# A change to a kernel

A Trainium2 kernel in Tile for eight cores. Each change is traced through the code before it is run; then its result is given, and at the end why.

## The inputs

From the reference program:

~~~python
D_MODEL = 1024
BATCH = 1
SEQ = 512
DEPTH = 2
CHUNK = 64
N_MIXERS = 2
N_CONV_LAYERS = (DEPTH + 1) // 2
N_SSD_LAYERS = DEPTH // 2
N_MOD = 6
EPS = 1e-6
SC_WIDTH = 3
M_EXPAND = 2
M_D_INNER = M_EXPAND * D_MODEL
M_HEAD_DIM = 64
M_N_HEADS = M_D_INNER // M_HEAD_DIM
M_N_GROUPS = 8
M_HEADS_PER_GROUP = M_N_HEADS // M_N_GROUPS
M_D_STATE = 128
M_CONV_WIDTH = 4
M_CONV_DIM = M_D_INNER + 2 * M_N_GROUPS * M_D_STATE
M_IN_DIM = M_D_INNER + M_CONV_DIM + M_N_HEADS
SSD_CHUNK = CHUNK
D_FF = -(-8 * D_MODEL // (3 * 256)) * 256
kernel_name = "hybrid_shortconv_ssd_streaming_trunk"
_drawn_inputs = setup_float32
def setup_float32(seed: int = 0) -> dict:
    key = jax.random.key(0)
    ks = jax.random.split(key, 20)
    f32 = jnp.float32
    nrm = lambda k, shape, scale: jax.random.normal(k, shape, f32) * scale
    dt_init = jnp.exp(jax.random.uniform(ks[11], (N_SSD_LAYERS, M_N_HEADS), f32,
                                         np.log(1e-3), np.log(1e-1)))
    return {
        "x": nrm(ks[0], (BATCH, SEQ, D_MODEL), 1.0),
        "c": nrm(ks[1], (BATCH, D_MODEL), 1.0),
        "ada_w": nrm(ks[2], (D_MODEL, DEPTH * N_MOD * D_MODEL), 0.5 * D_MODEL ** -0.5),
        "ada_b": nrm(ks[3], (DEPTH * N_MOD * D_MODEL,), 0.02),
        "norm_g": 1.0 + nrm(ks[4], (DEPTH, 4, D_MODEL), 0.02),
        "a_w_in": nrm(ks[5], (N_CONV_LAYERS, D_MODEL, 3 * D_MODEL), D_MODEL ** -0.5),
        "a_conv_w": nrm(ks[6], (N_CONV_LAYERS, SC_WIDTH, D_MODEL), SC_WIDTH ** -0.5),
        "a_w_out": nrm(ks[7], (N_CONV_LAYERS, D_MODEL, D_MODEL), D_MODEL ** -0.5),
        "m_w_in": nrm(ks[8], (N_SSD_LAYERS, D_MODEL, M_IN_DIM), D_MODEL ** -0.5),
        "m_conv_w": nrm(ks[9], (N_SSD_LAYERS, M_CONV_WIDTH, M_CONV_DIM), M_CONV_WIDTH ** -0.5),
        "m_conv_b": nrm(ks[10], (N_SSD_LAYERS, M_CONV_DIM), 0.02),
        "m_dt_bias": dt_init + jnp.log(-jnp.expm1(-dt_init)),
        "m_a_log": jnp.log(jax.random.uniform(ks[12], (N_SSD_LAYERS, M_N_HEADS), f32, 1.0, 16.0)),
        "m_d": 1.0 + nrm(ks[13], (N_SSD_LAYERS, M_N_HEADS), 0.1),
        "m_norm_g": 1.0 + nrm(ks[14], (N_SSD_LAYERS, M_D_INNER), 0.02),
        "m_w_out": nrm(ks[15], (N_SSD_LAYERS, M_D_INNER, D_MODEL), M_D_INNER ** -0.5),
        "f_w_in": nrm(ks[16], (DEPTH, D_MODEL, 2 * D_FF), D_MODEL ** -0.5),
        "f_w_out": nrm(ks[17], (DEPTH, D_FF, D_MODEL), D_FF ** -0.5),
    }
def setup_float32(seed=0):
    import zlib
    import numpy as np
    out = dict(_drawn_inputs(seed))
    spreads = {}
    factors = {'norm_g': 2.715, 'm_conv_b': 8.0, 'm_d': 28.264, 'm_norm_g': 42.831}
    for name, (base, spread) in spreads.items():
        noise = np.random.default_rng([zlib.crc32(name.encode()), seed]).standard_normal(out[name].shape)
        drawn = base * np.exp(spread * noise) if base else spread * noise
        out[name] = __import__('jax').numpy.asarray(drawn.astype(out[name].dtype))
    for name, factor in factors.items():
        out[name] = (out[name] * factor).astype(out[name].dtype)
    return out
def setup_inputs():
    return {k: jnp.asarray(v).astype(jnp.bfloat16) for k, v in setup_float32(0).items()}
~~~

## The kernel

This version passes the check below. Parts that the changes do not touch are left out, as marked.

~~~python
from concourse import mybir, bass
F32 = mybir.dt.float32
BF = mybir.dt.bfloat16
I32 = mybir.dt.int32
ALU = mybir.AluOpType
ACTF = mybir.ActivationFunctionType
AX = mybir.AxisListType
G8 = [list(range(8))]
ET = mybir.EngineType
CORES = ("core_a", "core_b", "hbm")
P = 128
T = 512
NPC = 2
PT = T // NPC
ST = PT // 8
CH = 128
NCH = PT // CH
FF = 352
EPS = 1e-6
def input_shard_spec():
    return {
        "c": (None, CORES),
        "ada_w": (CORES, None),
        "a_conv_w": (None, None, CORES),
        "a_w_out": (None, CORES, None),
        "m_dt_bias": (None, CORES),
        "m_a_log": (None, CORES),
        "m_d": (None, CORES),
        "m_norm_g": (None, CORES),
        "m_w_out": (None, CORES, None),
        "f_w_out": (None, CORES, None),
    }
class Op:
    def __init__(self, eng, dur, fn, lat, banks, ready, idx):
        self.eng, self.dur, self.fn, self.lat, self.banks, self.ready, self.idx = eng, dur, fn, lat, banks, ready, idx
        self.preds, self.succs, self.tail, self.uses = {}, [], 0.0, []
class Bank:
    def __init__(self):
        self.left, self.end, self.id = 0, 0.0, None
class Plan:
    def __init__(self):
        self.ops, self.writer, self.readers = [], {}, {}
    def op(self, eng, dur, rd, wr, fn, lat=0.0, banks=(), ready=0.0):
        o = Op(eng, dur, fn, lat, banks, ready, len(self.ops))
        self.ops.append(o)
        def dep(p, raw):
            if p is o:
                return
            d = 0.16 if p.eng != eng else (0.13 if raw and eng != "PE" else 0.0)
            if raw:
                d += p.lat
            o.preds[p] = max(o.preds.get(p, 0.0), d)
        for k in rd:
            if k in self.writer:
                dep(self.writer[k], True)
        for k in wr:
            if k in self.writer:
                dep(self.writer[k], True)
            for r in self.readers.get(k, ()):
                dep(r, False)
        for k in rd:
            self.readers.setdefault(k, []).append(o)
        for k in wr:
            self.writer[k] = o
            self.readers[k] = []
        for k in set(list(rd) + list(wr)):
            if isinstance(k, Bank):
                o.uses.append(k)
                k.left += 1
        return o
    def run(self, start, nbanks, busy, window=0.25):
        for o in self.ops:
            for p in o.preds:
                p.succs.append(o)
        for o in reversed(self.ops):
            o.tail = o.dur + max([s.preds[o] + s.tail for s in o.succs], default=0.0)
        wait = {o: len(o.preds) for o in self.ops}
        ready = {o: max(o.ready, start) for o in self.ops}
        cand = [o for o in self.ops if not wait[o]]
        free = {"PE": start, "ACT": start, "DVE": start, "POOL": start, "SP": start}
        pool = [(busy.get(i, start), i) for i in range(nbanks)]
        placed = 0
        while cand:
            best = None
            starts = []
            for o in cand:
                s = max(ready[o], free[o.eng])
                if o.banks:
                    if len(pool) < len(o.banks):
                        continue
                    pool.sort()
                    s = max(s, pool[len(o.banks) - 1][0])
                starts.append((s, o))
            assert starts, "no PSUM bank"
            s0, o0 = min(starts, key=lambda x: (x[0], -x[1].tail))
            s, o = max(((s, o) for s, o in starts if o.eng == o0.eng and s <= s0 + window), key=lambda x: (x[1].tail, -x[0]))
            cand.remove(o)
            for b in o.banks:
                b.id = pool.pop(0)[1]
            end = s + o.dur
            free[o.eng] = end
            o.fn()
            placed += 1
            for b in o.uses:
                b.left -= 1
                b.end = max(b.end, end)
                if not b.left:
                    pool.append((b.end + 0.16, b.id))
            for n in o.succs:
                ready[n] = max(ready[n], end + n.preds[o])
                wait[n] -= 1
                if not wait[n]:
                    cand.append(n)
        assert placed == len(self.ops), "cycle"
def kernel(tc, ins, outs):
    from contextlib import ExitStack
    nc = tc.nc
    out = outs[0]
    V, A, PE, PL, SP = nc.vector, nc.scalar, nc.tensor, nc.gpsimd, nc.sync
    with ExitStack() as es:
        es.enter_context(nc.allow_low_precision("bf16 matmul operands"))
        es.enter_context(nc.allow_non_contiguous_dma("small vectors"))
        const = es.enter_context(tc.tile_pool(name="const", bufs=1))
        wp = es.enter_context(tc.tile_pool(name="w", bufs=1))
        big = es.enter_context(tc.tile_pool(name="big", bufs=1))
        wk = es.enter_context(tc.tile_pool(name="wk", bufs=1))
        psum = es.enter_context(tc.tile_pool(name="psum", bufs=1, space=bass.MemoryType.PSUM))
        pbank = [psum.tile([P, 512], F32, name=f"bank{i}") for i in range(8)]
        def bank(i, dt=F32):
            return pbank[i][:] if dt == F32 else pbank[i][:].bitcast(dt)
        cvec = const.tile([P, 1], BF, name="cvec")
        v1 = const.tile([96, P], BF, name="v1")
        v2 = const.tile([96, P], BF, name="v2")
        with tc.manual_schedule(engines={ET.Activation}):
            A.dma_start(out=cvec[:], in_=ins["c"][0, :].rearrange("(p o) -> p o", o=1))
            A.preload_act_table_set("natural_log_exp_and_others")
            A.dma_start(out=v1[:], in_=ins["ada_b"][:].rearrange("(j q) -> j q", q=P))
            A.dma_start(out=v2[0:64, :], in_=ins["norm_g"][:, :, :].rearrange("i n (f q) -> (i n f) q", q=P))
            A.dma_start(out=v2[64:67, :], in_=ins["a_conv_w"][0, :, :])
        pid = SP.partition_id()
        queue = []
        depth = [4]
        mixing = [False]
        def load(out, in_):
            i = SP.dma_start(out=out, in_=in_)
            if len(queue) >= depth[0]:
                tc.add_manual_dep(i.ins, queue[-depth[0]].ins.name,
                                  mybir.DependencyInfo(mybir.DependencyClass.Sync, mybir.DependencyReason.DATA),
                                  reason="short load queue")
            queue.append(i)
            if mixing[0]:
                issue_small()
        smalls = []
        def small(out, in_):
            smalls.append((out, in_))
        def issue_small():
            if smalls:
                o, i = smalls.pop(0)
                SP.dma_start(out=o, in_=i)
        for k in range(2):
            small(v2[67 + 4 * k:71 + 4 * k, :],
                         ins["m_conv_w"][0, :, bass.ds(pid * 256 + k * P, P)])
        for k in range(2):
            small(v2[75 + 4 * k:79 + 4 * k, :],
                         ins["m_conv_w"][0, :, bass.ds(pid * P + 2048 + 1024 * k, P)])
        small(v2[83:85, :], ins["m_norm_g"][0, :].rearrange("(j q) -> j q", q=P))
        cb0 = const.tile([1, 4, P], BF, name="cb0")
        small(cb0[0:1, 0:2, :],
                     ins["m_conv_b"][0:1, bass.ds(pid * 256, 256)].rearrange("o (j q) -> o j q", q=P))
        for k in range(2):
            small(cb0[0:1, 2 + k, :], ins["m_conv_b"][0:1, bass.ds(pid * P + 2048 + 1024 * k, P)])
        dtb = const.tile([P, 4], BF, name="dtb")
        small(dtb[:], ins["m_dt_bias"][0:1, :].to_broadcast([P, 4]))
        alog = const.tile([P, 4], BF, name="alog")
        small(alog[:], ins["m_a_log"][0:1, :].to_broadcast([P, 4]))
        dsk = const.tile([P, 2], BF, name="dsk")
        dv = ins["m_d"][0, :].rearrange("(b h) -> h b", h=2)
        for h in range(2):
            small(dsk[64 * h:64 * h + 64, :], dv[h:h + 1, :].to_broadcast([64, 2]))
        ada = wp.tile([P, 96, P], BF, name="ada", tag="sh1")
        adav = ins["ada_w"][:, :].rearrange("p (j q) -> p j q", q=P)
        def load_ada(lo, hi):
            for j in range(lo, hi, 8):
                load(ada[:, j:j + 8, :], adav[:, j:j + 8, :])
        xboth = wp.tile([P, 8, 1024], BF, name="xboth", tag="sh0")
        xin = xboth[:, 0:4, :]
        xn = xboth[:, 4:8, :]
        xv = ins["x"][0, :, :].rearrange("(k p) d -> p k d", p=P)
        load(xin[:, 0, :], xv[:, 0, :])
        load_ada(0, 8)
        load(xin[:, 1, :], xv[:, 1, :])
        load_ada(8, 16)
        load(xin[:, 2, :], xv[:, 2, :])
        load(xin[:, 3, :], xv[:, 3, :])
        wa = wp.tile([P, 8, 3, P], BF, name="wa")
        for b in (1, 2, 0):
            for kh in range(2):
                load(wa[:, 4 * kh:4 * kh + 4, b, :],
                             ins["a_w_in"][0, 512 * kh:512 * kh + 512, bass.ds(pid * P + b * 1024, P)].rearrange("(k p) q -> p k q", p=P))
        load_ada(16, 48)
        wao = wp.tile([P, 8, P], BF, name="wao")
        load(wao[:], ins["a_w_out"][0, :, :].rearrange("p (f q) -> p f q", q=P))
        xo = const.tile([ST * NPC, 1024], BF, name="xo")
        for q in range(NPC):
            load(xo[q * ST:(q + 1) * ST, :], ins["x"][0, bass.ds(pid * ST + q * PT, ST), :])
        wfi, wfo = [], []
        def load_ffn(i):
            w = wp.tile([P, 8, 2, FF], BF, name=f"wfi{i}")
            for kh in range(2):
                for b in range(2):
                    load(w[:, 4 * kh:4 * kh + 4, b, :],
                                 ins["f_w_in"][i, 512 * kh:512 * kh + 512, bass.ds(pid * FF + b * 2816, FF)].rearrange("(k p) q -> p k q", p=P))
            wo = wp.tile([P, 3, 1024], BF, name=f"wfo{i}")
            for k in range(2):
# ... lines 215 to 222 left out
        wm = wp.tile([P, 8, 772], BF, name="wm")
        def wmcol(lo, n, off):
            for kh in range(2):
                load(wm[:, 4 * kh:4 * kh + 4, lo:lo + n],
                             ins["m_w_in"][0, 512 * kh:512 * kh + 512, bass.ds(off, n)].rearrange("(k p) q -> p k q", p=P))
# ... lines 228 to 233 left out
        wmo = wp.tile([P, 2, 1024], BF, name="wmo")
# ... lines 235 to 239 left out
        ident = const.tile([P, P], BF, name="ident")
# ... lines 241 to 243 left out
        ident8 = const.tile([P, P], BF, name="ident8")
        V.tensor_scalar(out=ident8[:], in0=ident[:], scalar1=0.125, scalar2=None, op0=ALU.mult)
        onesm = const.tile([P, P], BF, name="onesm")
        V.memset(onesm[:], 1.0 / 1024.0)
        onesf = const.tile([P, P], F32, name="onesf")
        V.memset(onesf[:], 1.0)
        onesr = const.tile([1, PT], BF, name="onesr")
        V.memset(onesr[:], 1.0)
        epsc = const.tile([P, 1], F32, name="epsc")
        V.memset(epsc[:], EPS)
        trif = const.tile([P, P], F32, name="trif")
        trib = const.tile([P, P], BF, name="trib")
        neg = const.tile([P, 4, P], BF, name="neg")
        def ssd_consts():
            PL.affine_select(out=trif[:], in_=onesf[:], compare_op=ALU.is_ge, fill=0.0, base=0,
                             pattern=[[1, P]], channel_multiplier=-1)
            PL.memset(neg[:], 0.0)
            for h in range(4):
                PL.affine_select(out=neg[:, h, :], in_=neg[:, h, :], compare_op=ALU.is_ge, fill=-1e30, base=0,
                                 pattern=[[1, P]], channel_multiplier=-1)
        def rsqrt(dst, ms, tmp):
            A.activation(out=tmp, in_=ms, func=ACTF.Ln, bias=epsc[:])
            A.activation(out=dst, in_=tmp, func=ACTF.Exp, scale=-0.5)
        def sigmoid(t, src):
            A.activation(out=t, in_=src, func=ACTF.Exp, scale=-1.0)
            A.activation(out=t, in_=t, func=ACTF.Ln, bias=1.0)
            A.activation(out=t, in_=t, func=ACTF.Exp, scale=-1.0)
        csg = const.tile([P, 1], F32, name="csg")
        with tc.high_priority():
            sigmoid(csg[:], cvec[:])
        sc = const.tile([P, 1], BF, name="sc")
        PL.tensor_tensor(out=sc[:], in0=csg[:], in1=cvec[:], op=ALU.mult)
        vt = const.tile([P, 192], F32, name="vt")
        modt = const.tile([P, 96], F32, name="modt")
        allps = {}
        def mod_dot(lo, hi, pm):
            PE.matmul(pm[:, 0:hi - lo], lhsT=v1[:], rhs=ident8[0:96, lo:hi], start=True, stop=False)
            for j in range(lo, hi):
                PE.matmul(pm[:, j - lo:j - lo + 1], lhsT=ada[:, j, :], rhs=sc[:], start=False, stop=j == hi - 1)
        def mod_share(lo, hi):
            n = hi - lo
            allps[lo] = const.tile([P, 8, n], F32, name=f"allp{lo}")
            with tc.collective(replica_groups=G8, shared_outs=[allps[lo][:]], sems=1, stream=f"m{lo}") as cc:
                inc = cc.remote_dma_broadcast_einops(allps[lo][:], parts[lo][:], remote_sem=cc.sems[0], repeat="R p f -> S p R f")
                cc.wait_inc(cc.sems[0], inc, acquire=[allps[lo][:]])
        parts = {lo: const.tile([P, hi - lo], F32, name=f"part{lo}") for lo, hi in ((0, 16), (16, 48), (48, 96))}
        def mod_fin(lo, hi):
            V.tensor_reduce(out=modt[:, lo:hi], in_=allps[lo][:].rearrange("p r j -> p j r"), axis=AX.X, op=ALU.add)
        def vec_transpose():
            pv = bank(1, BF)
            PE.transpose(pv[:, 0:67], v2[0:67, :], ident[0:67, 0:67])
            V.tensor_copy(vt[:, 96:163], pv[:, 0:67])
        Sv = const.tile([P, 4, 8], F32, name="Sv")
        Gv = const.tile([P, 4, 8], F32, name="Gv")
        def modj(L, k):
            return modt[:, (L * 3 + k) * 8:(L * 3 + k + 1) * 8]
        def ng(L, post):
            o = 96 + ((L // 2) * 4 + (L % 2) * 2 + post) * 8
            return vt[:, o:o + 8]
        def mod_pre(L):
            V.scalar_tensor_tensor(out=Sv[:, L, :], in0=modj(L, 1), scalar=1.0, in1=ng(L, 0), op0=ALU.add, op1=ALU.mult)
        def mod_post(L):
            V.tensor_tensor(out=Gv[:, L, :], in0=modj(L, 2), in1=ng(L, 1), op=ALU.mult)
        hfull = [big.tile([P, 8, 8, ST], BF, name=f"h{q}") for q in range(NPC)]
        xr = [big.tile([P, 8, ST], F32, name=f"xr{q}") for q in range(NPC)]
        dga = const.tile([P, 3, P], BF, name="dga")
        ssq = const.tile([P, 4], F32, name="ssq")
        rst = const.tile([P, 4], F32, name="rst")
        rlt = const.tile([P, 4], F32, name="rlt")
        def xhat(k):
            V.tensor_scalar(out=xn[:, k, :], in0=xin[:, k, :], scalar1=rst[:, k:k + 1], scalar2=None, op0=ALU.mult)
# ... lines 315 to 322 left out
        def first_h(q, f):
            o = hin[q][f // 4][:, f % 4, :]
            s = pts[q, f // 4][:, (f % 4) * 256:(f % 4 + 1) * 256]
            if f // 4:
                A.activation(out=o, in_=s, func=ACTF.Identity, scale=Sv[:, 0, f:f + 1], bias=modt[:, f:f + 1])
            else:
                V.tensor_scalar(out=o, in0=s, scalar1=Sv[:, 0, f:f + 1], scalar2=modt[:, f:f + 1],
                                op0=ALU.mult, op1=ALU.add)
        def sqa(k):
            A.activation(out=xn[:, k, :], in_=xin[:, k, :], func=ACTF.Square, scale=1.0 / 32.0, accum_out=ssq[:, k:k + 1])
        pts = {}
        hin = [[wk.tile([P, 4, PT], BF, name=f"hi{q}{fh}") for fh in range(2)] for q in range(NPC)]
        with tc.manual_schedule(engines={ET.Activation, ET.DVE, ET.PE}):
# ... lines 336 to 352 left out
            rsqrt(rst[:, 2:4], ssq[:, 2:4], rlt[:, 2:4])
        plan = Plan()
        op = plan.op
        COL = 0.00053
        def pv_(b, dt=F32):
            return bank(b.id, dt)
        ys = [wk.tile([P, 8, 8, ST], BF, name=f"ys{q}") for q in range(NPC)]
        ya = [wk.tile([P, 8, 8, ST], BF, name=f"ya{q}") for q in range(NPC)]
        held = []
        def y_partial(q, blocks):
            nb = len(blocks)
            bs = [Bank() for _ in range(4)]
            held.append(bs)
            passes = [list(range(nb))] if nb < 3 else [list(range(nb - 1)), [nb - 1]]
            def mm(fp, ps):
                for i in range(2):
                    for n in ps:
                        w, rhs, _ = blocks[n]
                        PE.matmul(pv_(bs[fp])[:, i * PT:(i + 1) * PT], lhsT=w(fp * 2 + i), rhs=rhs,
                                  start=n == 0 and i == 0, stop=n == nb - 1 and i == 1)
            def evac(fp):
                o = ys[q][:, :, 2 * fp:2 * fp + 2, :].rearrange("p r f t -> p f r t")
                i_ = pv_(bs[fp]).rearrange("p (f r t) -> p f r t", f=2, t=ST)
                if fp % 2:
                    V.tensor_copy(o, i_)
                else:
                    A.copy(o, i_)
            for ps in passes:
                for fp in range(4):
                    new = () if ps[0] else (bs if nb == 3 and fp == 0 else () if nb == 3 else (bs[fp],))
                    hold = [("hold", id(bs))]
                    op("PE", COL * PT * 2 * len(ps), [k for n in ps for k in blocks[n][2]] + ([] if len(new) == 4 else hold),
                       [bs[fp]] + (hold if len(new) == 4 else []),
                       lambda fp=fp, ps=ps: mm(fp, ps), banks=new)
                    if ps[-1] == nb - 1:
                        op("DVE" if fp % 2 else "ACT", 0.6 if fp % 2 else 0.48, [bs[fp]], [f"ys{q}.{fp}"], lambda fp=fp: evac(fp))
            def send():
                with tc.collective(replica_groups=G8, shared_outs=[ya[q][:]], sems=1, stream=f"q{q}") as cc:
                    inc = cc.remote_dma_broadcast_einops(
                        ya[q][:].rearrange("p r f t -> p r (f t)"), ys[q][:].rearrange("p r f t -> p r (f t)"),
                        remote_sem=cc.sems[0], rearrange="R p S e -> S p R e")
                    cc.wait_inc(cc.sems[0], inc, acquire=[ya[q][:]])
            op("POOL", 0.1, [f"ys{q}.{i}" for i in range(4)], [f"ya{q}"], send, lat=2.3)
        def bcf(ap):
            return ap.unsqueeze(2).to_broadcast([P, 8, ST])
        def bct(ap):
            return ap.unsqueeze(1).to_broadcast([P, 8, ST])
        csq = [wk.tile([P, 8, ST], BF, name=f"csq{q}") for q in range(NPC)]
        cgy = [wk.tile([P, 8, ST], F32, name=f"cgy{q}") for q in range(NPC)]
        ct1 = [wk.tile([P, 8, ST], F32, name=f"ct1{q}") for q in range(NPC)]
        crl = [wk.tile([P, ST], F32, name=f"crl{q}") for q in range(NPC)]
        crs = [wk.tile([P, ST], F32, name=f"crs{q}") for q in range(NPC)]
        hs = [wk.tile([P, 8, ST], BF, name=f"hs{q}") for q in range(NPC)]
        osd = [wk.tile([ST, 1024], BF, name=f"os{q}") for q in range(NPC)]
        def op_rsqrt(ms, col, n, q, dst, tmp, kd, kt):
            op("ACT", 0.18, [ms], [kt], lambda: A.activation(out=tmp, in_=col(), func=ACTF.Ln, bias=epsc[:]))
            op("ACT", 0.12, [kt], [kd], lambda: A.activation(out=dst, in_=tmp, func=ACTF.Exp, scale=-0.5))
        def chain(L, q):
            py, ms, ms2 = Bank(), Bank(), Bank()
            def isum():
                for s in range(8):
                    PE.matmul(pv_(py)[:, 0:PT], lhsT=ident[:], rhs=ya[q][:, s, :, :].rearrange("p f t -> p (f t)"),
                              start=s == 0, stop=s == 7)
            def mean(b):
                for f in range(8):
                    PE.matmul(pv_(b)[:, 0:ST], lhsT=onesm[:], rhs=csq[q][:, f, :], start=f == 0, stop=f == 7)
            def pyv():
                return pv_(py)[:, 0:PT].rearrange("p (f t) -> p f t", t=ST)
            mk = "mod1" if L < 2 else "mod2"
            mk2 = "mod1" if L < 1 else "mod2"
            op("PE", COL * PT * 8, [f"ya{q}"], [py], isum, banks=(py,))
            op("ACT", 0.27, [py], [f"csq{q}"], lambda: A.activation(out=csq[q][:], in_=pyv(), func=ACTF.Square))
            op("DVE", 0.34, [py, mk], [f"cgy{q}"], lambda: V.tensor_tensor(out=cgy[q][:], in0=pyv(), in1=bcf(Gv[:, L, :]), op=ALU.mult))
            op("PE", 0.2, [f"csq{q}"], [ms], lambda: mean(ms), banks=(ms,))
            op_rsqrt(ms, lambda: pv_(ms)[:, 0:ST], ST, q, crs[q][:], crl[q][:], f"crs{q}", f"crl{q}")
            op("DVE", 0.34, [f"cgy{q}", f"crs{q}"], [f"ct1{q}"],
               lambda: V.tensor_tensor(out=ct1[q][:], in0=cgy[q][:], in1=bct(crs[q][:]), op=ALU.mult))
            if L == 3:
                fin = Bank()
                op("DVE", 0.34, [f"ct1{q}", f"xr{q}"], [f"hs{q}"],
                   lambda: V.tensor_tensor(out=hs[q][:], in0=ct1[q][:], in1=xr[q][:], op=ALU.add))
                def turn():
                    for f in range(8):
                        PE.transpose(pv_(fin, BF)[0:ST, f * P:(f + 1) * P], hs[q][:, f, :], ident[:])
                def send():
                    orc = wp.tile([ST, 8, 1024], BF, name=f"orc{q}", tag=f"sh{q}")
                    with tc.collective(replica_groups=G8, shared_outs=[orc[:]], sems=1, stream=f"q{q}") as cc:
                        inc = cc.remote_dma_broadcast_einops(orc[:], osd[q][:], remote_sem=cc.sems[0], repeat="R p e -> S p R e")
                        cc.wait_inc(cc.sems[0], inc, acquire=[orc[:]])
                    SP.dma_start(out=out[0, q * PT:(q + 1) * PT, :].rearrange("(r t) d -> t r d", t=ST), in_=orc[:])
                op("PE", 0.6, [f"hs{q}"], [fin], turn, banks=(fin,))
                op("ACT", 0.5, [fin], [f"os{q}a"], lambda: A.copy(osd[q][:, 0:512], pv_(fin, BF)[0:ST, 0:512]))
                op("DVE", 0.6, [fin], [f"os{q}b"], lambda: V.tensor_copy(osd[q][:, 512:1024], pv_(fin, BF)[0:ST, 512:1024]))
                op("POOL", 0.1, [f"os{q}a", f"os{q}b"], [], send, lat=6.0)
                return
            op("DVE", 0.34, [f"ct1{q}", f"xr{q}"], [f"xr{q}"],
               lambda: V.tensor_tensor(out=xr[q][:], in0=ct1[q][:], in1=xr[q][:], op=ALU.add))
            op("ACT", 0.31, [f"xr{q}"], [f"csq{q}"], lambda: A.activation(out=csq[q][:], in_=xr[q][:], func=ACTF.Square))
            op("DVE", 0.34, [f"xr{q}", mk2], [f"cgy{q}"],
               lambda: V.tensor_tensor(out=cgy[q][:], in0=xr[q][:], in1=bcf(Sv[:, L + 1, :]), op=ALU.mult))
            op("PE", 0.2, [f"csq{q}"], [ms2], lambda: mean(ms2), banks=(ms2,))
            op_rsqrt(ms2, lambda: pv_(ms2)[:, 0:ST], ST, q, crs[q][:], crl[q][:], f"crs{q}", f"crl{q}")
            op("DVE", 0.34, [f"cgy{q}", f"crs{q}"], [f"ct1{q}"],
               lambda: V.tensor_tensor(out=ct1[q][:], in0=cgy[q][:], in1=bct(crs[q][:]), op=ALU.mult))
            op("DVE", 0.34, [f"ct1{q}", mk2], [f"hs{q}"],
               lambda: V.tensor_tensor(out=hs[q][:], in0=ct1[q][:], in1=bcf(modj(L + 1, 0)), op=ALU.add))
            def send():
                with tc.collective(replica_groups=G8, shared_outs=[hfull[q][:]], sems=1, stream=f"q{q}") as cc:
                    inc = cc.remote_dma_broadcast_einops(
                        hfull[q][:].rearrange("p r f t -> p r (f t)"), hs[q][:].rearrange("p f t -> p (f t)"),
                        remote_sem=cc.sems[0], repeat="R p e -> S p R e")
                    cc.wait_inc(cc.sems[0], inc, acquire=[hfull[q][:]])
            op("POOL", 0.1, [f"hs{q}"], [f"h{q}"], send, lat=2.3)
        def proj(dst, q, w):
            for k in range(8):
                PE.matmul(dst, lhsT=w(k), rhs=hfull[q][:, :, k, :], start=k == 0, stop=k == 7)
        def op_proj(q, w, n=P, ready=0.0):
            b = Bank()
            op("PE", COL * PT * 8, [f"h{q}"], [b], lambda: proj(pv_(b)[0:n, 0:PT], q, w), banks=(b,), ready=ready)
            return b
        def start(q):
            bs = [Bank(), Bank()]
            for k in (2 * q, 2 * q + 1):
                if q:
                    op("DVE", 0.4, [], [f"xn{k}"], lambda k=k: xhat(k))
            def flips(fh):
                pts[q, fh] = pt = pv_(bs[fh], BF)
                for i in range(4):
                    for kk in range(2):
                        PE.transpose(pt[:, i * 256 + kk * P:i * 256 + (kk + 1) * P],
                                     xn[:, 2 * q + kk, (4 * fh + i) * P:(4 * fh + i + 1) * P], ident[:])
            for fh in range(2):
                if q:
                    op("PE", 0.6, [f"xn{2 * q}", f"xn{2 * q + 1}"], [bs[fh]], lambda fh=fh: flips(fh), banks=(bs[fh],))
            for i in range(4):
                for fh in range(2):
                    f = 4 * fh + i
                    op("ACT" if fh else "DVE", 0.45 if fh else 0.32, [bs[fh]] if q else [], [f"hin{q}"] if f == 7 else [f"hin{q}.{f}"],
                       lambda f=f: first_h(q, f))
        def extras():
            b, b2, b3, b4 = Bank(), Bank(), Bank(), Bank()
            op("PE", 0.9, [], [b], lambda: mod_dot(16, 48, pv_(b)), banks=(b,), ready=15.0)
            op("DVE", 0.1, [b], ["part16"], lambda: V.tensor_copy(parts[16][:], pv_(b)[:, 0:32]))
            op("POOL", 0.1, ["part16"], ["allp16"], lambda: mod_share(16, 48), lat=2.5)
            op("DVE", 0.75, ["allp16"], ["mod1"], lambda: (mod_fin(16, 48), mod_post(0), mod_pre(1), mod_post(1)))
            def rows():
                for f in range(8):
                    PE.transpose(pv_(b2, BF)[:, f * 64:(f + 1) * 64], xo[:, f * P:(f + 1) * P], ident[0:64, 0:64])
            op("PE", 0.5, [], [b2], rows, banks=(b2,), ready=17.0)
            for q in range(NPC):
                op("DVE", 0.33, [b2], [f"xr{q}"], lambda q=q: V.tensor_copy(
                    xr[q][:], pv_(b2, BF)[:, 0:512].rearrange("p (f t) -> p f t", t=64)[:, :, q * ST:(q + 1) * ST]))
        def extras2():
            b, b2 = Bank(), Bank()
            op("PE", 1.35, [], [b], lambda: mod_dot(48, 96, pv_(b)), banks=(b,), ready=38.0)
            op("DVE", 0.1, [b], ["part48"], lambda: V.tensor_copy(parts[48][:], pv_(b)[:, 0:48]))
            op("POOL", 0.1, ["part48"], ["allp48"], lambda: mod_share(48, 96), lat=3.0)
            op("DVE", 1.0, ["allp48"], ["mod2"],
               lambda: (mod_fin(48, 96), mod_pre(2), mod_post(2), mod_pre(3), mod_post(3)))
            op("POOL", 1.5, [], ["trif"], ssd_consts, ready=35.0)
            op("DVE", 0.15, ["trif"], ["trib"], lambda: V.tensor_copy(trib[:], trif[:]))
            op("PE", 0.1, [], [b2], lambda: PE.transpose(pv_(b2, BF)[:, 0:85], v2[0:85, :], ident[0:85, 0:85]), banks=(b2,), ready=38.0)
            op("DVE", 0.1, [b2], ["vm"], lambda: V.tensor_copy(vm[:], pv_(b2, BF)[:, 67:85]))
            for i in range(16):
                op("DVE", 0.165, ["vm"], [f"dgm{i // 4}"] if i % 4 == 3 else [f"dgm{i // 4}.{i}"],
                   lambda b=i // 4, k=i % 4: V.tensor_scalar(out=dgm[:, b, k, :], in0=ident[:], scalar1=vm[:, 4 * b + k:4 * b + k + 1],
                                                             scalar2=None, op0=ALU.mult))
            op("DVE", 0.1, ["vm"], ["dskf"], lambda: V.tensor_copy(dskf[:], dsk[:]))
            for i in range(2):
                op("DVE", 0.165, ["dskf"], [f"dgd{i}"],
                   lambda b=i: V.tensor_scalar(out=dgd[:, b, :], in0=ident[:], scalar1=dskf[:, b:b + 1], scalar2=None, op0=ALU.mult))
            op("ACT", 0.1, ["vm"], ["na0"], lambda: A.activation(out=na[:], in_=alog[:], func=ACTF.Exp))
            op("DVE", 0.1, ["na0"], ["na"], lambda: V.tensor_scalar(out=na[:], in0=na[:], scalar1=-1.0, scalar2=None, op0=ALU.mult))
            op("DVE", 0.05, [], ["pre0"], lambda: V.memset(pre[:, :, 0:3], 0.0))
        cv = big.tile([P, 2 + T], BF, name="cv")
        V.memset(cv[:, 0:2], 0.0)
        csb = [wk.tile([P, PT], BF, name=f"csb{q}") for q in range(NPC)]
        bsb = [wk.tile([P, PT], BF, name=f"bsb{q}") for q in range(NPC)]
        bu = [wk.tile([P, PT], BF, name=f"bu{q}") for q in range(NPC)]
        def conv_mixer(q):
            def proj0(b, s):
                for n, k in enumerate((0, 4, 1, 5, 2, 6, 3, 7)):
                    PE.matmul(pv_(b)[:, 0:PT], lhsT=wa[:, k, s, :], rhs=hin[q][k // 4][:, k % 4, :], start=n == 0, stop=n == 7)
            hk = [f"hin{q}"] + [f"hin{q}.{f}" for f in range(7)]
            bc, bv, bb, b4 = Bank(), Bank(), Bank(), Bank()
            op("PE", 1.3, hk, [bc], lambda: proj0(bc, 1), banks=(bc,))
            op("ACT", 0.27, [bc], [f"csb{q}"], lambda: A.copy(csb[q][:], pv_(bc)[:, 0:PT]))
            op("PE", 1.3, hk, [bv], lambda: proj0(bv, 2), banks=(bv,))
            op("DVE", 0.34, [bv, f"csb{q}"], [f"cv{q}"],
               lambda: V.tensor_tensor(out=cv[:, 2 + q * PT:2 + (q + 1) * PT], in0=pv_(bv)[:, 0:PT], in1=csb[q][:], op=ALU.mult))
            op("PE", 1.3, hk, [bb], lambda: proj0(bb, 0), banks=(bb,))
            op("ACT", 0.27, [bb], [f"bsb{q}"], lambda: A.copy(bsb[q][:], pv_(bb)[:, 0:PT]))
            def taps():
                for k in range(3):
                    PE.matmul(pv_(b4)[:, 0:PT], lhsT=dga[:, k, :], rhs=cv[:, q * PT + k:q * PT + k + PT], start=k == 0, stop=k == 2)
            op("PE", 0.45, [f"cv{i}" for i in range(q + 1)], [b4], taps, banks=(b4,))
            op("DVE", 0.34, [b4, f"bsb{q}"], [f"bu{q}"],
               lambda: V.tensor_tensor(out=bu[q][:], in0=pv_(b4)[:, 0:PT], in1=bsb[q][:], op=ALU.mult))
            y_partial(q, [(lambda f: wao[:, f, :], bu[q][:], [f"bu{q}"])])
        gu = [wk.tile([P, 3, PT], BF, name=f"gu{q}") for q in range(NPC)]
        fth = [wk.tile([P, PT], F32, name=f"fth{m}") for m in range(3)]
        def ffn(i, q):
            for m in range(3):
                n = 128 if m < 2 else 96
                rdy = (24.0 if m == 0 else 0.0) if i == 0 else 0.0
                bg = op_proj(q, lambda k, m=m, n=n: wfi[i][:, k, 0, m * P:m * P + n], n, rdy)
                th = fth[m][0:n, :]
                op("ACT", 0.27, [bg], [f"fth{m}"], lambda bg=bg, th=th, n=n: A.activation(out=th, in_=pv_(bg)[0:n, 0:PT], func=ACTF.Exp, scale=-1.0))
                op("ACT", 0.31, [], [f"fth{m}"], lambda th=th: A.activation(out=th, in_=th, func=ACTF.Ln, bias=1.0))
                op("ACT", 0.31, [], [f"fth{m}"], lambda th=th: A.activation(out=th, in_=th, func=ACTF.Exp, scale=-1.0))
                bu_ = op_proj(q, lambda k, m=m, n=n: wfi[i][:, k, 1, m * P:m * P + n], n)
                op("DVE", 0.34, [bg], [f"fth{m}"],
                   lambda bg=bg, th=th, n=n: V.tensor_tensor(out=th, in0=th, in1=pv_(bg)[0:n, 0:PT], op=ALU.mult))
                op("DVE", 0.34, [bu_, f"fth{m}"], [f"gu{q}.{m}"],
                   lambda b=bu_, th=th, n=n, m=m: V.tensor_tensor(out=gu[q][0:n, m, :], in0=th, in1=pv_(b)[0:n, 0:PT], op=ALU.mult))
            blocks = []
            for m in range(3):
                n = 128 if m < 2 else 96
                blocks.append((lambda f, m=m, n=n: wfo[i][0:n, m, f * P:(f + 1) * P], gu[q][0:n, m, :], [f"gu{q}.{m}"]))
            y_partial(q, blocks)
        vm = const.tile([P, 18], F32, name="vm")
        dgm = const.tile([P, 4, 4, P], BF, name="dgm")
        dgd = const.tile([P, 2, P], BF, name="dgd")
        na = const.tile([P, 4], F32, name="na")
        dskf = const.tile([P, 2], F32, name="dskf")
        pre = big.tile([P, 4, 4 + T], BF, name="pre")
        xbc = big.tile([P, 4, T], BF, name="xbc")
        state = big.tile([P, 4, 64], F32, name="state")
        stateb = big.tile([P, 4, 64], BF, name="stateb")
        sth = [wk.tile([P, 2 * PT], F32, name=f"sth{i}") for i in range(2)]
        def op_sig(b, t, key):
            op("ACT", 0.48, [b], [key], lambda: A.activation(out=t, in_=pv_(b), func=ACTF.Exp, scale=-1.0))
            op("ACT", 0.52, [], [key], lambda: A.activation(out=t, in_=t, func=ACTF.Ln, bias=1.0))
            op("ACT", 0.52, [], [key], lambda: A.activation(out=t, in_=t, func=ACTF.Exp, scale=-1.0))
        sM = [wk.tile([P, 4, P], BF, name=f"sM{c}") for c in range(NCH)]
        sxw = [wk.tile([P, 4, 64], BF, name=f"sxw{c}") for c in range(NCH)]
        sy1 = [wk.tile([P, 256], F32, name=f"sy1{c}") for c in range(NCH)]
        sy2 = [wk.tile([P, 256], BF, name=f"sy2{c}") for c in range(NCH)]
        def ssd(q):
            t0 = q * PT
            n = 4 * NCH
            def wt(name, shape, dt=F32):
                return wk.tile(shape, dt, name=f"{name}{q}")
            hc = ys[q][:].rearrange("p r f t -> p (r f t)").rearrange("p (f c) -> p f c", f=8)
            yk = [f"ys{q}.{i}" for i in range(4)]
            for r in range(NCH):
                op("DVE", 0.34, [f"h{q}"], yk, lambda r=r: V.tensor_copy(
                    hc[:, :, r * CH:(r + 1) * CH].rearrange("p f (r t) -> p f r t", t=ST),
                    hfull[q][:, 4 * r:4 * r + 4, :, :].rearrange("p r f t -> p f r t")))
            for b in (2, 3, 0, 1):
                bk = op_proj(q, lambda k, b=b: wm[:, k, 256 + b * P:256 + (b + 1) * P])
                op("DVE" if b % 2 else "ACT", 0.33 if b % 2 else 0.27, [bk, "pre0"], [f"pre{b}.{q}"],
                   lambda b=b, bk=bk: (V.tensor_copy if b % 2 else A.copy)(pre[:, b, 3 + t0:3 + t0 + PT], pv_(bk)[:, 0:PT]))
            bd, bc = Bank(), Bank()
            def dts():
                for c in range(NCH):
                    for k in range(8):
                        PE.matmul(pv_(bd)[:, 4 * c:4 * c + 4], lhsT=hc[:, k, c * CH:(c + 1) * CH], rhs=wm[:, k, 768:772], start=k == 0, stop=k == 7)
            dx, ab, dt, ldt = wt("sdx", [P, NCH, 4]), wt("sab", [P, NCH, 4]), wt("sdt", [P, NCH, 4]), wt("sldt", [P, n])
            da, dah, dal = wt("sda", [P, NCH, 4]), wt("sdah", [P, NCH, 4], BF), wt("sdal", [P, NCH, 4], BF)
            ecd, bE, dte, wst = wt("secd", [P, 2, NCH, 4]), wt("sbE", [P, n]), wt("sdte", [P, n]), wt("swst", [P, NCH, 4])
            K = lambda s: f"{s}{q}"
            op("PE", 0.5, yk, [bd], dts, banks=(bd,))
            op("DVE", 0.08, [bd], [K("dx")], lambda: V.tensor_tensor(
                out=dx[:], in0=pv_(bd)[:, 0:n].rearrange("p (c h) -> p c h", h=4), in1=dtb[:].unsqueeze(1).to_broadcast([P, NCH, 4]), op=ALU.add))
            op("DVE", 0.08, [K("dx")], [K("ab")], lambda: V.scalar_tensor_tensor(
                out=ab[:], in0=dx[:], scalar=-1.0, in1=dx[:], op0=ALU.mult, op1=ALU.max))
            op("ACT", 0.1, [], [K("ab")], lambda: A.activation(out=ab[:], in_=ab[:], func=ACTF.Exp, scale=-1.0))
            op("ACT", 0.1, [], [K("ab")], lambda: A.activation(out=ab[:], in_=ab[:], func=ACTF.Ln, bias=1.0))
            op("DVE", 0.08, [K("ab"), K("dx")], [K("dt")], lambda: V.scalar_tensor_tensor(
                out=dt[:], in0=dx[:], scalar=1e-30, in1=ab[:], op0=ALU.max, op1=ALU.add))
            op("ACT", 0.1, [K("dt")], [K("ldt")], lambda: A.activation(out=ldt[:], in_=dt[:].rearrange("p c h -> p (c h)"), func=ACTF.Ln))
            op("DVE", 0.08, [K("dt"), "na"], [K("da")], lambda: V.tensor_tensor(
                out=da[:], in0=dt[:], in1=na[:].unsqueeze(1).to_broadcast([P, NCH, 4]), op=ALU.mult))
            op("DVE", 0.08, [K("da")], [K("dah")], lambda: V.tensor_copy(dah[:], da[:]))
            op("DVE", 0.08, [K("da"), K("dah")], [K("dal")], lambda: V.tensor_tensor(out=dal[:], in0=da[:], in1=dah[:], op=ALU.subtract))
            def cums():
                PE.matmul(pv_(bc)[:, 0:n], lhsT=trif[:], rhs=da[:].rearrange("p c h -> p (c h)"), start=True, stop=True)
                PE.matmul(pv_(bc)[:, n:2 * n], lhsT=onesf[:], rhs=da[:].rearrange("p c h -> p (c h)"), start=True, stop=True)
            op("PE", 0.4, [K("da"), "trif"], [bc], cums, banks=(bc,))
            op("DVE", 0.08, [bc, K("ldt")], [K("bE")], lambda: V.tensor_tensor(out=bE[:], in0=ldt[:], in1=pv_(bc)[:, 0:n], op=ALU.subtract))
            op("DVE", 0.08, [bc, K("bE")], [K("dte")], lambda: V.tensor_tensor(out=dte[:], in0=pv_(bc)[:, n:2 * n], in1=bE[:], op=ALU.add))
            op("ACT", 0.08, [bc], [K("ecd")], lambda: A.activation(
                out=ecd[:].rearrange("p a c h -> p (a c h)"), in_=pv_(bc)[:, 0:2 * n], func=ACTF.Exp))
            op("ACT", 0.1, [K("dte")], [K("wst")], lambda: A.activation(out=wst[:].rearrange("p c h -> p (c h)"), in_=dte[:], func=ACTF.Exp))
            E = wt("sE", [P, NCH, 4, P], BF)
            for c in range(NCH):
                bp = Bank()
                def decays(c=c, bp=bp):
                    pcs = pv_(bp)
                    for h in range(4):
                        o = pcs[:, h * P:(h + 1) * P]
                        PE.matmul(o, lhsT=dah[:, c, h:h + 1].to_broadcast([P, P]), rhs=trib[:], start=h == 0, stop=False)
                        PE.matmul(o, lhsT=dal[:, c, h:h + 1].to_broadcast([P, P]), rhs=trib[:], start=False, stop=h == 3)
                    PE.matmul(pcs, lhsT=ident[:], rhs=neg[:].rearrange("p h l -> p (h l)"), start=False, stop=True,
                              skip_group_check=True)
                op("PE", 0.85, [K("dah"), K("dal"), "trib", "trif"], [bp], decays, banks=(bp,))
                for h in range(4):
                    op("ACT", 0.25, [bp, K("bE")], [f"E{q}{c}{h}"], lambda c=c, h=h, bp=bp: A.activation(
                        out=E[:, c, h, :], in_=pv_(bp)[:, h * P:(h + 1) * P], func=ACTF.Exp, bias=bE[:, 4 * c + h:4 * c + h + 1]))
            for b2 in (1, 0):
                bk = Bank()
                for i in range(2):
                    b = 2 * b2 + i
                    def taps(b=b, i=i, bk=bk):
                        for k in range(4):
                            PE.matmul(pv_(bk)[:, i * PT:(i + 1) * PT], lhsT=dgm[:, b, k, :], rhs=pre[:, b, t0 + k:t0 + k + PT],
                                      start=k == 0, stop=False)
                        PE.matmul(pv_(bk)[:, i * PT:(i + 1) * PT], lhsT=cb0[:, b, :], rhs=onesr[:], start=False, stop=True)
                    op("PE", COL * PT * 5, [f"pre{b}.{x}" for x in range(q + 1)] + [f"dgm{b}"], [bk], taps, banks=() if i else (bk,))
                op_sig(bk, sth[b2][:], f"sth{b2}")
                op("DVE", 0.6, [bk, f"sth{b2}"], [f"xbc{b2}.{q}"], lambda b2=b2, bk=bk: V.tensor_tensor(
                    out=xbc[:, 2 * b2:2 * b2 + 2, t0:t0 + PT], in0=sth[b2][:].rearrange("p (b t) -> p b t", b=2),
                    in1=pv_(bk).rearrange("p (b t) -> p b t", b=2), op=ALU.mult))
            bz = Bank()
            for c in range(NCH):
                def zs(c=c):
                    for k in range(8):
                        PE.matmul(pv_(bz)[:, c * PT:(c + 1) * PT], lhsT=hc[:, k, c * CH:(c + 1) * CH], rhs=wm[:, k, 0:256],
                                  start=k == 0, stop=k == 7)
                op("PE", COL * PT * 8, yk, [bz], zs, banks=() if c else (bz,))
            op_sig(bz, sth[1][:], "sth1")
            sz = wt("ssz", [P, NCH, PT], BF)
            op("DVE", 0.6, [bz, "sth1"], [K("sz")], lambda: V.tensor_tensor(
                out=sz[:].rearrange("p c e -> p (c e)"), in0=sth[1][:], in1=pv_(bz), op=ALU.mult))
            ss, rl, rg = wt("sss", [P, NCH]), wt("srl", [P, NCH]), wt("srg", [P, NCH])
            yz, yt, yn = wt("syz", [P, NCH, 256], BF), wt("syt", [P, NCH, 256], BF), wt("syn", [P, 2, PT], BF)
            bn = Bank()
            for c in range(NCH):
                tc0 = t0 + c * CH
                first = q == 0 and c == 0
                last = q == NPC - 1 and c == NCH - 1
                Kc = lambda s, c=c: f"{s}{q}{c}"
                cbs, xb_ = wt(f"scb{c}", [P, P], BF), wt(f"sxb{c}", [P, 3 * P], BF)
                M, xw, y1, y2 = sM[c], sxw[c], sy1[c], sy2[c]
                b1, b2_, by = Bank(), Bank(), Bank()
                op("PE", 0.08, [f"xbc1.{q}"], [b1], lambda b1=b1, tc0=tc0: PE.matmul(
                    pv_(b1)[:, 0:P], lhsT=xbc[:, 2, tc0:tc0 + CH], rhs=xbc[:, 3, tc0:tc0 + CH], start=True, stop=True), banks=(b1,))
                op("ACT", 0.16, [b1], [Kc("cbs")], lambda b1=b1, cbs=cbs: A.copy(cbs[:], pv_(b1)[:, 0:P]))
                def flip3(b2_=b2_, tc0=tc0):
                    for b in (2, 0, 1):
                        PE.transpose(pv_(b2_, BF)[:, b * P:(b + 1) * P], xbc[:, b, tc0:tc0 + CH], ident[:])
                op("PE", 0.22, [f"xbc1.{q}", f"xbc0.{q}"], [b2_], flip3, banks=(b2_,))
                op("ACT", 0.37, [b2_], [Kc("sxb")], lambda b2_=b2_, xb_=xb_: A.copy(xb_[:], pv_(b2_, BF)[:, 0:384]))
                op("DVE", 0.34, [f"E{q}{c}{h}" for h in range(4)] + [Kc("cbs")], [f"M.{c}"], lambda c=c, M=M, cbs=cbs: V.tensor_tensor(
                    out=M[:], in0=E[:, c], in1=cbs[:].unsqueeze(1).to_broadcast([P, 4, P]), op=ALU.mult))
                if not last:
                    op("DVE", 0.34, [b2_, K("wst")], [f"xw.{c}"], lambda c=c, b2_=b2_, xw=xw: V.tensor_tensor(
                        out=xw[:], in0=pv_(b2_, BF)[:, 0:256].rearrange("p (h e) -> p h e", h=4),
                        in1=wst[:, c, :].unsqueeze(2).to_broadcast([P, 4, 64]), op=ALU.mult))
                def ymm(c=c, by=by, M=M, xb_=xb_, first=first, tc0=tc0):
                    Y = pv_(by)
                    for b in range(2):
                        PE.matmul(Y[:, b * P:(b + 1) * P], lhsT=xbc[:, b, tc0:tc0 + CH], rhs=dgd[:, b, :], start=b == 0, stop=b == 1)
                    for h in range(4):
                        PE.matmul(Y[:, h * 64:(h + 1) * 64], lhsT=M[:, h, :], rhs=xb_[:, h * 64:(h + 1) * 64], start=False,
                                  stop=True, skip_group_check=True)
                    if not first:
                        PE.matmul(Y[:, 256:512], lhsT=xbc[:, 3, tc0:tc0 + CH], rhs=stateb[:].rearrange("p h e -> p (h e)"),
                                  start=False, stop=True, skip_group_check=True)
                op("PE", 0.45, [f"M.{c}", Kc("sxb"), f"xbc0.{q}", f"xbc1.{q}", "dgd0", "dgd1"] + ([] if first else ["stateb"]), [by], ymm, banks=(by,))
                if not last:
                    bs = Bank()
                    op("PE", 0.15, [Kc("sxb"), f"xw.{c}"], [bs], lambda bs=bs, xb_=xb_, xw=xw: PE.matmul(
                        pv_(bs)[:, 0:256], lhsT=xb_[:, 256:384], rhs=xw[:].rearrange("p h e -> p (h e)"), start=True, stop=True), banks=(bs,))
                    if first:
                        op("DVE", 0.33, [bs], ["state"], lambda bs=bs: V.tensor_copy(
                            state[:], pv_(bs)[:, 0:256].rearrange("p (h e) -> p h e", h=4)))
                    else:
                        op("DVE", 0.34, [K("ecd")], ["state"], lambda c=c: V.tensor_tensor(
                            out=state[:], in0=state[:], in1=ecd[:, 1, c, :].unsqueeze(2).to_broadcast([P, 4, 64]), op=ALU.mult))
                        op("DVE", 0.34, [bs], ["state"], lambda bs=bs: V.tensor_tensor(
                            out=state[:], in0=state[:], in1=pv_(bs)[:, 0:256].rearrange("p (h e) -> p h e", h=4), op=ALU.add))
                    op("POOL", 0.35, ["state"], ["stateb"], lambda: PL.tensor_copy(stateb[:], state[:]))
                if first:
                    op("DVE", 0.34, [by, K("sz")], [Kc("yz")], lambda c=c, by=by: V.tensor_tensor(
                        out=yz[:, c, :], in0=pv_(by)[:, 0:256], in1=sz[:, c, :], op=ALU.mult))
                else:
                    op("DVE", 0.34, [by, K("ecd")], [f"y1.{c}"], lambda c=c, by=by, y1=y1: V.tensor_tensor(
                        out=y1[:].rearrange("p (h e) -> p h e", h=4), in0=pv_(by)[:, 256:512].rearrange("p (h e) -> p h e", h=4),
                        in1=ecd[:, 0, c, :].unsqueeze(2).to_broadcast([P, 4, 64]), op=ALU.mult))
                    op("DVE", 0.34, [by, f"y1.{c}"], [f"y2.{c}"], lambda by=by, y1=y1, y2=y2: V.tensor_tensor(
                        out=y2[:], in0=y1[:], in1=pv_(by)[:, 0:256], op=ALU.add))
                    op("DVE", 0.2, [f"y2.{c}", K("sz")], [Kc("yz")], lambda c=c, y2=y2: V.tensor_tensor(
                        out=yz[:, c, :], in0=y2[:], in1=sz[:, c, :], op=ALU.mult))
                op("ACT", 0.4, [Kc("yz")], [Kc("yt"), Kc("ss")], lambda c=c: A.activation(
                    out=yt[:, c, :], in_=yz[:, c, :], func=ACTF.Square, scale=1.0 / 16.0, accum_out=ss[:, c:c + 1]))
                op("ACT", 0.19, [Kc("ss")], [Kc("rl")], lambda c=c: A.activation(out=rl[:, c:c + 1], in_=ss[:, c:c + 1], func=ACTF.Ln, bias=epsc[:]))
                op("ACT", 0.1, [Kc("rl")], [Kc("rg")], lambda c=c: A.activation(out=rg[:, c:c + 1], in_=rl[:, c:c + 1], func=ACTF.Exp, scale=-0.5))
                op("DVE", 0.2, [Kc("yz"), Kc("rg")], [Kc("yt")], lambda c=c: V.tensor_scalar(
                    out=yt[:, c, :], in0=yz[:, c, :], scalar1=rg[:, c:c + 1], scalar2=None, op0=ALU.mult))
                def back(c=c):
                    for b in range(2):
                        PE.transpose(pv_(bn, BF)[:, b * PT + c * CH:b * PT + (c + 1) * CH], yt[:, c, b * P:(b + 1) * P], ident[:])
                op("PE", 0.15, [Kc("yt")], [bn], back, banks=() if c else (bn,))
            op("ACT", 0.36, [bn], [K("yn0")], lambda: A.activation(out=yn[:, 0, :], in_=pv_(bn, BF)[:, 0:PT], func=ACTF.Copy, scale=vm[:, 16:17]))
            op("DVE", 0.26, [bn], [K("yn1")], lambda: V.tensor_scalar(
                out=yn[:, 1, :], in0=pv_(bn, BF)[:, PT:2 * PT], scalar1=vm[:, 17:18], scalar2=None, op0=ALU.mult))
            y_partial(q, [(lambda f, b=b: wmo[:, b, f * P:(f + 1) * P], yn[:, b, :], [K(f"yn{b}")]) for b in range(2)])
        DEPTH4 = 4
        start(0)
        start(1)
        for L in range(DEPTH4):
            for q in range(NPC):
                if L == 0:
                    conv_mixer(q)
                    if q == 0:
                        extras()
                elif L == 2:
                    ssd(q)
                else:
                    ffn(L // 2, q)
            for q in range(NPC):
                chain(L, q)
                if L == 0 and q == 0:
                    extras2()
        with tc.manual_schedule(engines={ET.PE, ET.Pool, ET.DVE, ET.Activation}):
            plan.run(9.0, 8, {2: 12.0, 3: 12.0, 0: 9.0, 1: 9.0})
~~~

## The check

Each version is built for the chip and then run in the instruction-level simulator with its race detector on. The run must end, and the outputs must be finite and agree with the reference within bounds. A version can fail by a data race, a semaphore race, a deadlock, NaN or inf, wrong values, a read of memory that it has not written, or a refusal by the build. The simulator fills memory that was never written with NaN and refuses most reads of bytes that still belong to an earlier tile. Tile gives a tile its slot at its first write; tiles of one tag take their slots in the order in which the code first writes them, while other ready work may be reordered; a deadlock over slots is found when the kernel is built. The race detector takes semaphore waits and drains, with what follows from them, as order. Queue order serves between TensorE's matmuls and transposes, except in the row-tile case below; on another engine it does not order a compute instruction's write after an earlier compute instruction's read, whatever the distance. It also counts as data races, when nothing orders them, two engines on one PSUM bank and 32-partition quadrant, reads included; two matmuls from different row tiles of one tiling mode into one bank and quadrant; and two Pool instructions in which different Q7 cores both read or both write the same 16 partitions, the cores being counted from each operand's start partition. A wait on an engine's compute instruction covers its earlier compute instructions. Most reads of SBUF or PSUM bytes last written under another tensor's name are refused, padding included.

## Change 1, to the kernel above

~~~diff
--- before.py
+++ after.py
@@ -17,6 +17,9 @@
 NCH = PT // CH
 FF = 352
 EPS = 1e-6
+LEAD = [[3.0, 0.0]] * 4
+LEADC = 2.0
+LEADX = 10.0
 def input_shard_spec():
     return {
         "c": (None, CORES),
@@ -39,10 +42,11 @@
         self.left, self.end, self.id = 0, 0.0, None
 class Plan:
     def __init__(self):
-        self.ops, self.writer, self.readers = [], {}, {}
+        self.ops, self.writer, self.readers, self.lead = [], {}, {}, 0.0
     def op(self, eng, dur, rd, wr, fn, lat=0.0, banks=(), ready=0.0):
         o = Op(eng, dur, fn, lat, banks, ready, len(self.ops))
         self.ops.append(o)
+        o.lead = self.lead
         def dep(p, raw):
             if p is o:
                 return
@@ -92,12 +96,13 @@
                     s = max(s, pool[len(o.banks) - 1][0])
                 starts.append((s, o))
             assert starts, "no PSUM bank"
-            s0, o0 = min(starts, key=lambda x: (x[0], -x[1].tail))
-            s, o = max(((s, o) for s, o in starts if o.eng == o0.eng and s <= s0 + window), key=lambda x: (x[1].tail, -x[0]))
+            s0, o0 = min(starts, key=lambda x: (x[0], -x[1].tail - x[1].lead))
+            s, o = max(((s, o) for s, o in starts if o.eng == o0.eng and s <= s0 + window), key=lambda x: (x[1].tail + x[1].lead, -x[0]))
             cand.remove(o)
             for b in o.banks:
                 b.id = pool.pop(0)[1]
             end = s + o.dur
+            o.at = s
             free[o.eng] = end
             o.fn()
             placed += 1
@@ -659,7 +664,7 @@
                             PE.matmul(pv_(bk)[:, i * PT:(i + 1) * PT], lhsT=dgm[:, b, k, :], rhs=pre[:, b, t0 + k:t0 + k + PT],
                                       start=k == 0, stop=False)
                         PE.matmul(pv_(bk)[:, i * PT:(i + 1) * PT], lhsT=cb0[:, b, :], rhs=onesr[:], start=False, stop=True)
-                    op("PE", COL * PT * 5, [f"pre{b}.{x}" for x in range(q + 1)] + [f"dgm{b}"], [bk], taps, banks=() if i else (bk,))
+                    op("PE", COL * PT * 5, [f"pre{b}.{x}" for x in range(q + 1)] + [f"dgm{b}"] + [f"dgm{b}.{4 * b + x}" for x in range(3)], [bk], taps, banks=() if i else (bk,))
                 op_sig(bk, sth[b2][:], f"sth{b2}")
                 op("DVE", 0.6, [bk, f"sth{b2}"], [f"xbc{b2}.{q}"], lambda b2=b2, bk=bk: V.tensor_tensor(
                     out=xbc[:, 2 * b2:2 * b2 + 2, t0:t0 + PT], in0=sth[b2][:].rearrange("p (b t) -> p b t", b=2),
@@ -754,17 +759,21 @@
         start(1)
         for L in range(DEPTH4):
             for q in range(NPC):
+                plan.lead = LEAD[L][q]
                 if L == 0:
                     conv_mixer(q)
                     if q == 0:
+                        plan.lead = LEADX
                         extras()
                 elif L == 2:
                     ssd(q)
                 else:
                     ffn(L // 2, q)
             for q in range(NPC):
+                plan.lead = LEAD[L][q] + LEADC
                 chain(L, q)
                 if L == 0 and q == 0:
+                    plan.lead = 0.0
                     extras2()
         with tc.manual_schedule(engines={ET.PE, ET.Pool, ET.DVE, ET.Activation}):
             plan.run(9.0, 8, {2: 12.0, 3: 12.0, 0: 9.0, 1: 9.0})
~~~

### Trace

1. The hunks in order.
   - New constants LEAD `[[3.0, 0.0]] * 4`, LEADC 2.0, LEADX 10.0.
   - `Plan.__init__` gains `lead` 0.0, and each op copies it at creation.
   - Both selection keys in `run` use `tail + lead`, and `o.at = s` is recorded.
   - The ssd `taps` op reads three more keys per `b`.
   - The layer loop sets `plan.lead` before conv/ssd/ffn, extras, chain and extras2.
   - No tile, shape, tag, semaphore or instruction is added. What can move is the order in which `o.fn()` is called, and so each engine's queue order and the bank ids.

2. Are the new names defined when read? `start(0)` and `start(1)` run before the loop, with `self.lead` 0.0 from `__init__`. `o.lead = self.lead` is set on every op. `LEAD[L][q]` is indexed with L 0..3 and q 0..1, so it stays in range. `o.at` has no printed reader. Both keys are tuples of numbers, so no two Op objects are ever compared. Nothing fails here.

3. What can a changed priority break? An op becomes a candidate only when `wait[n]` reaches 0, so emission stays a topological order of the key graph. Tile derives its waits from the emitted order. Wrong order therefore needs a real dependence with no key. The remaining steps look for one.

4. The dgm keys. For i = 0, 1, 2 the write key is `f"dgm{i // 4}.{i}"`, giving dgm0.0, dgm0.1, dgm0.2; i = 3 writes dgm0. For b = 3 the names are dgm3.12, .13, .14 and dgm3. The new reads are `f"dgm{b}.{4 * b + x}"`: b = 0 gives dgm0.0..2 and b = 3 gives dgm3.12..14. All match. extras2 is called at L = 0, so these writers exist before ssd at L = 2. Before this hunk only the fourth tap matrix was awaited; now all four are.

5. Could the q = 0 flipped x be overwritten before it is read? Its `first_h` ops carry no bank key (`[bs[fh]] if q else []`), and the lines that fill `pts[0, fh]` are left out. The pool is seeded with banks 2 and 3 at 12.0, the others at 9.0. From 9.0 the candidates are the q = 0 `first_h` ops, `xhat` for k = 2, 3 and the pre0 memset, all with lead 0. ACT needs 4 × 0.45 = 1.8; DVE 4 × 0.32 + 2 × 0.4 = 2.08, so both end near 11.1. Only the q = 1 flips take banks then, and they get the two earliest. conv_mixer(0) reads `hin0` and `hin0.0..6`, hence follows all eight. The lead-10 extras carry `ready=15.0` and 17.0. Banks 2 and 3 are not reused before those reads.

6. Mixer and chain keys.
   - conv: csb, cv, bsb and bu are all keyed; q = 1 taps read cv0 and cv1.
   - chain: py → csq and cgy; ms → crl → crs; ct1 → xr; cgy again, then ct1, hs and h. A rewritten key waits for its earlier readers through `for r in self.readers.get(k, ())`.
   - `mk` for L = 0, 1 is mod1, which runs mod_post(0), mod_pre(1) and mod_post(1). `mk2` is mod1 only at L = 0, where `modj(1, 0)` is columns 24..31, inside 16..48. L = 1 waits for mod2.
   - xr0 and xr1 are written by extras, registered before either chain(0, q).

7. ffn shares `fth[m]` between q = 0 and q = 1, and the leads differ there. Each q = 1 Exp writes `fth{m}`, so it waits for the q = 0 final multiply, a registered reader. `gu{q}.{m}` is read by the PE passes that use it. The sharing is ordered.

8. ssd.
   - `hc` lies in ys[q]; its two copies write all four ys keys, which wait for the previous send. `dts` and `zs` read the same keys, and the later evacuations wait for both.
   - state: the (0,1) multiply waits for the Pool copy that read state at (0,0). The Pool copy at (0,1) waits for ymm(0,1), a reader of stateb created earlier. ymm(1,0) then reads that copy.
   - sM, sxw, sy1, sy2 and sth are shared over q, but each has a key without q, so reuse is ordered.
   - `vm[:, 16:17]` in the yn op has no vm key; the path vm → dgm → taps → xbc → ymm → yz → yt → bn closes it.

9. Shared tags. orc0 takes sh0 from xboth, and orc1 takes sh1 from ada. ada's last read is mod_dot(48, 96); mod2 depends on it and chain(1..3) on mod2, so a lead of 0 on extras2 cannot push it past orc1. xboth's last reads feed hin1 and stand far earlier.

10. Can bank allocation run dry at `assert starts, "no PSUM bank"`? In ffn a y_partial takes four banks once gu.0 and gu.1 exist, then needs gu.2. Being stuck would need both q holding four while the q = 0 m = 2 `bu_` projection is unplaced. That projection needs only h0 and now has lead 3 over q = 1, so the lead pulls the stream in front further ahead. In ssd, a taps bank waits for a second taps op whose pre comes from an op_proj bank; decays banks wait for bc; bn waits for the second chunk. Several held at once could in principle fill eight, and q = 0 priority makes the two streams overlap less. A full hand simulation is not possible, so a small risk remains.

11. Queue effects. The sends of each q alternate ya and h by keys, so stream order within a q is fixed, and every core builds the same plan. PSUM: the skill's PSUM page says any two different engines on one bank and quadrant collide, reads included. Here each bank is one tile, so Tile serialises engine pairs whichever id the pool hands out. Interleaved accumulation groups: the same page warns that a second `first_mm` clears the first group's bits. A Bank goes back to the pool only when `left` is 0, so two open Banks never share an id. The taps and zs halves in one bank are ordered by the write key, and the first half is finished before the second one's start.

12. Weighing. The added keys name existing writers, and no unkeyed dependence turned up that the leads could invert. The riskiest reordered access is the q = 0 `first_h` read of its flipped bank, closed by `hk = [f"hin{q}"] + ...` and by the 15.0 ready time of extras. The remaining doubt is the bank assertion. The forecast is a pass.

Verdict before the run: it passes the check (chance of passing: 90 in 100).

### Result

The version passed the check.

## Why change 1 passed

A near version read memory that it had not written, or went out of bounds:

~~~text
concourse.bass_interp.WorkerFailure: Worker process crashed during simulation: 1 (exit code 1), 2 (exit code 1), 3 (exit code 1), 4 (exit code 1), 5 (exit code 1), 6 (exit code 1), 8 (exit code 1)
Worker 1 raised RuntimeError: Attempt to read data for sbuf tensor dgm_343 (id: 86) accessed memory that's uninitialized
(The other workers' errors are in this exception's `raised`, and on stderr.)
~~~

From that version to this one:

~~~diff
--- before.py
+++ after.py
@@ -665,5 +665,5 @@
                                       start=k == 0, stop=False)
                         PE.matmul(pv_(bk)[:, i * PT:(i + 1) * PT], lhsT=cb0[:, b, :], rhs=onesr[:], start=False, stop=True)
-                    op("PE", COL * PT * 5, [f"pre{b}.{x}" for x in range(q + 1)] + [f"dgm{b}"], [bk], taps, banks=() if i else (bk,))
+                    op("PE", COL * PT * 5, [f"pre{b}.{x}" for x in range(q + 1)] + [f"dgm{b}"] + [f"dgm{b}.{4 * b + x}" for x in range(3)], [bk], taps, banks=() if i else (bk,))
                 op_sig(bk, sth[b2][:], f"sth{b2}")
                 op("DVE", 0.6, [bk, f"sth{b2}"], [f"xbc{b2}.{q}"], lambda b2=b2, bk=bk: V.tensor_tensor(
~~~

The place closest to breaking is the `taps` read of `dgm`. Sixteen DVE ops fill it. The fourth of each group writes key `dgm{b}`, and the first three write `dgm{b}.{i}`, which nothing read before the fourth hunk of the change. `run` calls `o.fn()` in the order it picks ops, and, apart from a lack of free banks, its start time (`ready=` included) and its rank, only the predecessors that the keys put in `preds` keep an op from being picked. Tile takes its dependences from that emitted order, so a matmul emitted before the write of its tap matrix gets no wait for it.

Without a reader, those three ops have no successor. Their tail is their own duration, 0.165, and their lead is 0.0, so DVE ranks them below ops with a longer path behind them, while `dgm{b}` carries the whole SSD path. The near version has the leads but not the keys, and its message says that `dgm_343` was read uninitialized. The blocks concerned are likely among taps 0 to 2, since only the fourth was awaited; the message names no index.

The kernel before the change also lacked the keys. No line protected it; likely its schedule emitted the writes in time. The added `[f"dgm{b}.{4 * b + x}" for x in range(3)]` matches the written names, dgm0.0 to dgm3.14, so all four writers precede `taps`. It also makes the tail of `taps` part of the tail of those three ops. The rule comes from the code, the failure from the message.

On a chip. No chip run of this version is shown, and a pass in the simulator leaves that open.

The trace in hindsight. The forecast was right. Step 4 decided it: it matched the added keys to their writers and saw that only the fourth tap matrix had been awaited. It did not go on to the uninitialized read that this allows.

Step 5 is false in "so both end near 11.1": ACT ends at 9.0 + 1.8 = 10.8; DVE, at 9.0 + 2.08 = 11.08, fits. Its "they get the two earliest" does not hold by the plan's durations either. The q = 0 `first_h` ops have the longer tail, so DVE takes them before `xhat`. The first q = 0 projection can then start at 10.8 + 0.16 = 10.96 and takes a bank before the flips, whose inputs are ready at 11.24. The step's conclusion stands, since that projection waits for all eight `first_h` ops and six banks are seeded ahead of banks 2 and 3.

Step 12 is false in "The riskiest reordered access is the q = 0 `first_h` read": it is the `taps` read of `dgm`, as the near version's message shows.

The pass settles step 10's doubt about `assert starts, "no PSUM bank"` for these leads. Step 5 rested partly on the left-out lines that fill `pts[0, fh]`.

To carry over. When a change alters priorities in a scheduler that emits instructions in the order it picks them, check that every slice of a tile that a picked op writes has a key that its reader lists, or a path of keys that leads to its reader, not only the last slice written.
